# A change to a kernel

A Trainium2 kernel in raw Bass. Each change is traced through the code before it is run; then its result is given, and at the end why.

## The inputs

From the reference program:

~~~python
D_MODEL = 1024
BATCH = 1
SEQ = 512
DEPTH = 2
GRID_W = 64
CTX_LEN = 256
N_MOD = 9
D_FF = 2816
MACARON = 0.5
A_HEADS = 8
QK_NOPE = 64
QK_ROPE = 32
V_DIM = 64
Q_RANK = 384
KV_RANK = 256
A_WIDTH = A_HEADS * V_DIM
ATTN_SCALE = 1.0 / math.sqrt(QK_NOPE + QK_ROPE)
ROPE_BASE = 10000.0
Q_BLOCK = 128
CHUNK = 128
B_GROUPS = 4
B_GROUP_CH = 128
B_WIDTH = B_GROUPS * B_GROUP_CH
OFF_KV = Q_RANK
OFF_KR = Q_RANK + KV_RANK
OFF_B = OFF_KR + QK_ROPE
IN_E = OFF_B + 2 * B_WIDTH
CONV_W = 31
LN_EPS = 1e-5
RMS_EPS = 1e-6
ALPHA = (2 * DEPTH) ** 0.25
BETA = (8 * DEPTH) ** -0.25
N_EVEN = (DEPTH + 1) // 2
N_ODD = DEPTH // 2
_first_inputs = first_inputs
_narrow_inputs = first_inputs
DEPTH_2 = 1
GLA_HEADS = 4
GLA_DK = 128
GLA_DV = 128
GLA_RANK = 16
GLA_TAU = 16.0
GLA_CHUNK = 16
DIL_PATTERNS = ((128, 1), (512, 4), (2048, 16))
DIL_GROUPS = 3
DIL_HEADS = 4
DIL_DH = 128
DIL_BLOCK = 128
N_GROUPS = 4
EXPERTS_PER_GROUP = 8
N_EXPERTS = N_GROUPS * EXPERTS_PER_GROUP
TOP_K = 2
def setup_inputs(seed=0):
    out = dict(first_inputs(seed))
    for name, value in second_inputs(seed + 1).items():
        if name != "x":
            out[name + "_2"] = value
    return out
def setup_inputs(seed=0):
    import zlib
    import numpy as np
    out = dict(_drawn_inputs(seed))
    spreads = {}
    factors = {'gla_out_norm_g_2': 3.579,
     'dil_q_norm_g_2': 8.0,
     'dil_k_norm_g_2': 8.0,
     'b_branch_gate_2': 8.0,
     'b_router_group_2': 6.793,
     'b_router_expert_2': 6.36,
     'norm2_g_2': 2.827}
    for name, (base, spread) in spreads.items():
        noise = np.random.default_rng([zlib.crc32(name.encode()), seed]).standard_normal(out[name].shape)
        drawn = base * np.exp(spread * noise) if base else spread * noise
        out[name] = jnp.asarray(drawn.astype(out[name].dtype))
    for name, factor in factors.items():
        out[name] = (out[name] * factor).astype(out[name].dtype)
    return out
~~~

## The kernel

This version passes the check below. Parts that the changes do not touch are left out, as marked.

~~~python
import math
from contextlib import ExitStack
import concourse.bass as bass
from concourse import mybir
P = 128
ACT = mybir.ActivationFunctionType
ALU = mybir.AluOpType
AXX = mybir.AxisListType.X
F32 = mybir.dt.float32
F32R = mybir.dt.float32r
U32 = mybir.dt.uint32
I32 = mybir.dt.int32
D = 1024
KD = D // P
S = 512
# ... lines 16 to 19 left out
KF = FF // P
FG = 8
FGS, FREST = KF // FG, KF % FG
# ... lines 23 to 170 left out
def plan_weights(k):
# ... lines 172 to 179 left out
    def ffn_plan(l, s, extra=None):
# ... lines 181 to 196 left out
        w.plan(FGS, 0, group(0, FG), per=len(group_loads(FG, extra)))
        w.plan(0, len(group_loads(FREST, extra)), group(FGS, FREST), per=2 * len(group_loads(FG, extra)))
# ... lines 199 to 414 left out
def idle_products(k, pe, bank, n):
    for _ in range(n):
        pe.matmul(bank[:, 0:P], k.ident[:], k.ones[:], start=True, stop=True)
def unread(k):
    return k.PS[2][:, 7 * P:]
# ... lines 420 to 426 left out
def ffn_stage(k, name, l, s, idx, segments, extra=None, norm=None, gate=None):
# ... lines 428 to 433 left out
    with ExitStack() as st:
# ... lines 435 to 440 left out
        s_hi, s_lo, s_mod, s_xhi, s_xlo, s_tile, s_silu, s_mul, s_fhi, s_flo, s_scaled, s_add = (
# ... lines 442 to 450 left out
        cols = k.PS[3][:, T0:T0 + 144].rearrange("p (m w) -> p m w", w=2)
        block = st.enter_context(nc.Block())
        G, U, Y = k.PS[0:2], k.PS[2:4], k.PS[0:2]
        CREDIT = 2
        @block.sync
        def _(sp):
            def used(first, n):
                def of_load(i, r):
                    what, at = group_loads(n, extra)[r]
                    if what == "mod":
                        return s_acc, (i + first) * (A * KD * conds) + (at + 1) * KD * conds
                    return s_lo, (i + first) * CH + (at + 1)
                return of_load
            W.ahead(sp, lambda i, r: (s_lo, r + 1), used(0, FG), used(FGS, FREST))
        @block.gpsimd
        def _(pool):
            pool.wait_ge(s_mod, KD)
            for kk in range(KD):
                ins = pool.tensor_scalar(k.X[:, kk, 0:T], k.X[:, kk, 0:T], ALPHA, 0.0, ALU.mult, ALU.add)
            ins.then_inc(s_scaled, 1)
        @block.tensor
        def _(pe):
            def group(i, n):
                for c in range(n + 4):
                    pe.wait_ge(s_lo, i * CH + (c + 1))
                    rows = KD if c < n else n
                    hi, lo = wide(w_hi[:, c % 2, :], 256, rows), wide(w_lo[:, c % 2, :], 256, rows)
                    x_hi, x_lo = (h_hi, h_lo) if c < n else (f_hi, f_lo)
                    bank = (Y if c >= n else U if c % 2 else G)
                    def free(b):
                        f = 2 * (c // 2) + b
                        m = 2 * (c - n) + b
                        if c >= n and m < 2:
                            pe.wait_ge(s_silu, i * FG + (n - 1 + b))
                        elif c >= n or (c % 2 == 0 and f < 2):
                            pe.wait_ge(s_add, i * KD + ((m if c >= n else f) - 1 + CREDIT))
                        elif c % 2 == 0:
                            pe.wait_ge(s_silu, i * FG + (f - 1))
                        elif f >= 2:
                            pe.wait_ge(s_mul, i * FG + (f - 1))
                    def step(b, kk):
                        return split_product(pe, bank[b], hi[:, kk, b * P:(b + 1) * P], lo[:, kk, b * P:(b + 1) * P],
                                             x_hi[:, kk, :], x_lo[:, kk, :], halves, kk == 0, kk == rows - 1)
                    if c == 1 and gate:
                        pe.wait_ge(s_gate, 1)
                    if c in (0, n):
                        free(0)
                        free(1)
                        for kk in range(rows):
                            if c == 0:
                                pe.wait_ge(s_xlo, kk + 1)
                            else:
                                pe.wait_ge(s_flo, i * FG + (kk + 1))
                            for b in range(2):
                                ins = step(b, kk)
                                if kk == rows - 1:
                                    ins.then_inc(s_tile, 1)
                    else:
                        for b in range(2):
                            free(b)
                            for kk in range(rows):
                                ins = step(b, kk)
                            ins.then_inc(s_tile, 1)
                    if c >= n:
                        columns(i, n, range(c - 2 if c == n else c - 1, c))
                    elif c and c % 2 == 0:
                        pe.wait_ge(s_mul, i * FG + c)
                        columns(i, n, range(c - 2, c))
            def columns(i, n, steps):
                before = sum(extras_of(n, extra)[:steps[0]])
                for q in range(before, before + sum(extras_of(n, extra)[c] for c in steps)):
                    pe.wait_ge(s_acc, i * (A * KD * conds) + (q + 1) * KD * conds)
                    for half in range(2):
                        j = i * (2 * A) + (2 * (extra.first + q) + half)
                        for w in range(conds):
                            out = cols[:, j:j + 1, w] if isinstance(j, int) else cols[:, bass.ds(j, 1), w]
                            ins = pe.matmul(out, acc[:, q % slots, w, half * P:(half + 1) * P], k.ones[:, 0:1], start=True, stop=True)
                    ins.then_inc(s_col, 1)
            if gate:
                chosen, rows = gate
# ... lines 531 to 540 stand in the diff
                rows = KD if c < n or c >= CH else n
                raw = W.take_in_loop(act, i, 2 + group_loads(n, extra).index(("ffn", c)) if c > 1 or i else c, per)
                act.activation(w_hi[:, c % 2, 0:rows * 256], raw[:, 0:rows * 256], ACT.Copy).then_inc(s_hi, 1)
            def group(i, n, last=False):
                for c in range(n + 4):
                    if c < n:
                        for b in range(2):
                            f = 2 * (c // 2) + b
                            if c % 2 == 0:
                                act.wait_ge(s_tile, i * (2 * CH) + (2 * c + b + 1))
                                if f >= 2:
                                    act.wait_ge(s_flo, i * FG + (f - 1))
                                act.activation(tmp[:, b, :], G[b][:, 0:T], ACT.Silu).then_inc(s_silu, 1)
                            else:
                                act.wait_ge(s_mul, i * FG + (f + 1))
                                act.activation(f_hi[:, f, :], tmp[:, b, :], ACT.Copy).then_inc(s_fhi, 1)
                    if not last or c + 2 < n + 4:
                        act.wait_ge(s_tile, i * (2 * CH) + (2 * c + 2))
                        chunk_hi(i, c + 2, n)
            chunk_hi(0, 0, FG)
            def normed(kk):
                if norm:
                    act.wait_ge(s_nrm, kk + 1)
                    act.activation(k.X[:, kk, 0:T], k.X[:, kk, 0:T], ACT.Identity, scale=norm[0](kk), bias=norm[1](kk)).then_inc(s_xn, 1)
            normed(0)
            for kk in range(KD):
                if kk + 1 < KD:
                    normed(kk + 1)
                act.wait_ge(s_mod, kk + 1)
                act.activation(h_hi[:, kk, :], tmp[:, kk % 2, :], ACT.Copy).then_inc(s_xhi, 1)
            chunk_hi(0, 1, FG)
            with act.Fori(0, FGS) as i:
                group(i, FG)
            group(FGS, FREST, last=True)
        @block.vector
        def _(dve):
            def chunk_lo(i, c, n):
                rows = KD if c < n or c >= CH else n
                dve.wait_ge(s_hi, i * CH + (c + 1))
                raw = W.slot(2 + group_loads(n, extra).index(("ffn", c)) if c > 1 else c)
                dve.tensor_tensor(w_lo[:, c % 2, 0:rows * 256], raw[:, 0:rows * 256],
                                  w_hi[:, c % 2, 0:rows * 256].bitcast(F32), ALU.subtract).then_inc(s_lo, 1)
            def group(i, n, last=False):
                for c in range(n + 4):
                    for b in range(2):
                        f, m = 2 * (c // 2) + b, 2 * (c - n) + b
                        if c >= n:
                            dve.wait_ge(s_tile, i * (2 * CH) + (2 * c + b + 1))
                            for which, at, width in segments:
                                j = 24 * idx + 16 + m
                                ins = dve.scalar_tensor_tensor(k.X[:, m, at:at + width], Y[b][:, at:at + width], mod[:, which, j:j + 1],
                                                               k.X[:, m, at:at + width], ALU.mult, ALU.add)
                            ins.then_inc(s_add, 1)
                            if last and m:
                                running_sum(dve, k, T, m, lambda m: dve.wait_ge(s_add, i * KD + (m + 1 + CREDIT)), s_sum)
                        elif c % 2:
                            dve.wait_ge(s_silu, i * FG + (f + 1))
                            dve.wait_ge(s_tile, i * (2 * CH) + (2 * c + b + 1))
                            dve.tensor_tensor(tmp[:, b, :], tmp[:, b, :], U[b][:, 0:T], ALU.mult).then_inc(s_mul, 1)
                            dve.wait_ge(s_fhi, i * FG + (f + 1))
                            dve.tensor_tensor(f_lo[:, f, :], tmp[:, b, :], f_hi[:, f, :].bitcast(F32), ALU.subtract).then_inc(s_flo, 1)
                    before = sum(extras_of(n, extra)[:c])
                    for q in range(before, before + extras_of(n, extra)[c]):
                        modulation(i, n, q)
                    if not last or c + 2 < n + 4:
                        chunk_lo(i, c + 2, n)
            def modulation(i, n, q):
                w = wide(W.take_in_loop(dve, i, 2 + group_loads(n, extra).index(("mod", q)), per))
                done = i * (A * KD * conds) + q * KD * conds
                if q >= slots:
                    dve.wait_ge(s_col, i * A + (q - slots + 1))
                for kk in range(KD):
                    for x in range(conds):
                        out = acc[:, q % slots, x, :]
                        if kk == 0:
                            ins = dve.tensor_scalar(out, w[:, kk, :], k.cond[:, x, kk:kk + 1], None, ALU.mult)
                        else:
                            dve.wait_ge(s_acc, done + ((kk - 1) * conds + x + 1))
                            ins = dve.scalar_tensor_tensor(out, w[:, kk, :], k.cond[:, x, kk:kk + 1], out, ALU.mult, ALU.add)
                        ins.then_inc(s_acc, 1)
            dve.sem_inc(s_add, CREDIT)
# ... lines 622 to 652 left out
            with dve.Fori(0, FGS) as i:
                group(i, FG)
            group(FGS, FREST, last=True)
            if extra:
                dve.wait_ge(s_col, (FGS + 1) * A)
                finish_modulation(dve, lambda ins: chained(dve, s_ch, n, ins), k.mod[extra.layer], cols, k.b_mod(extra.layer),
                                  extra.first // 4, 9, conds)
        W.skip(2 + FGS * per + len(group_loads(FREST, extra)))
# ... lines 661 to 667 left out
class Boundary:
# ... lines 669 to 700 left out
    def pe_mean(self, pe, u):
        if u == 0 and self.idle["mean"]:
            self.wait_added(pe, KD - 2, u)
            idle_products(self.k, pe, self.bank(u, 2), self.idle["mean"])
        self.wait(pe, "summed", KD - 1, u)
        self.inc(pe.matmul(self.sums(u)[0], self.k.ones[:], self.k.x_sum[:, self.half(u)], start=True, stop=True), "mean", u)
    def pe_var(self, pe, u):
        idle_products(self.k, pe, self.bank(u, u), self.idle["var"][u])
# ... lines 709 to 892 left out
class Opening:
    def region(self, w, c):
        return w[:, SLOT * (c % 2):SLOT * (c % 2) + SLOT]
    def pe_head(self, pe, nb, during):
        k = self.k
        for u in range(2):
            for c in range(2):
# ... lines 900 to 903 left out
                if c == 0:
                    idle_products(k, pe, k.PS[0][:, 512 * u:], nb.idle["lo"][u])
# ... lines 906 to 914 left out
class Ffn(Opening):
    def __init__(self, k, st, name, l, s, idx, extra, bufs, base):
# ... lines 917 to 922 left out
        (self.s_hi, self.s_lo, self.s_mod, self.s_xhi, self.s_xlo, self.s_tile, self.s_silu, self.s_mul, self.s_fhi, self.s_flo, self.s_scaled,
         self.s_add) = (sem("weights_hi"), sem("weights_lo"), sem("modulated"), sem("h_hi"), sem("h_lo"), sem("tiles"), sem("silu"),
# ... lines 925 to 929 left out
        self.loads = 2 + FGS * self.per + len(group_loads(FREST, extra))
    CREDIT = 2
# ... lines 932 to 942 left out
    def sync(self, sp):
# ... lines 944 to 950 left out
        self.k.weights.ahead(sp, lambda i, r: (self.s_lo, r + 1), used(0, FG), used(FGS, FREST))
    def pe_columns(self, pe, i, n, steps):
        before = sum(extras_of(n, self.extra)[:steps[0]])
# ... lines 954 to 969 left out
    def pe_chunk(self, pe, i, n, c, x_ready=None):
        k = self.k
        G, U, Y = k.PS[0:2], k.PS[2:4], k.PS[0:2]
# ... lines 973 to 976 left out
        bank = (Y if c >= n else U if c % 2 else G)
        def free(b):
# ... lines 979 to 982 left out
            elif c >= n or (c % 2 == 0 and f < 2):
                pe.wait_ge(self.s_add, i * KD + ((m if c >= n else f) - 1 + self.CREDIT))
# ... lines 985 to 1013 left out
    def pe_tail(self, pe, nb, during):
        pe.wait_ge(self.s_silu, FGS * FG + FREST)
        for u in range(2):
            for j, t in enumerate(ORDER[u]):
                pe.wait_ge(self.s_lo, FGS * CH + (FREST + t + 1))
                hi, lo = (wide(self.tail_region(w, t), 256, FREST) for w in (self.w_hi, self.w_lo))
                for b in range(2):
# ... lines 1021 to 1024 left out
                    for kk in range(FREST):
                        if u == 0 and x == 0:
                            pe.wait_ge(self.s_flo, FGS * FG + (kk + 1))
# ... lines 1028 to 1036 left out
    def act_tail_hi(self, act, t):
        raw = self.raw(act, FGS, FREST + t, FREST)
        act.activation(self.tail_region(self.w_hi, t), raw[:, 0:FREST * 256], ACT.Copy).then_inc(self.s_hi, 1)
    def act_gate(self, act, i, c, halves=False):
        k = self.k
        for b in range(2):
            f = 2 * (c // 2) + b
            tmp = self.tmp[:, b, :]
            if c % 2 == 0:
# ... lines 1046 to 1048 left out
                G = by_bank(k.PS[b]) if halves else k.PS[b][:, 0:S]
                act.activation(split_halves(tmp) if halves else tmp, G, ACT.Silu).then_inc(self.s_silu, 1)
# ... lines 1051 to 1078 left out
    def dve_tail_lo(self, dve, t):
        dve.wait_ge(self.s_hi, FGS * CH + (FREST + t + 1))
        dve.tensor_tensor(self.tail_region(self.w_lo, t), self.slot(FGS, FREST + t, FREST)[:, 0:FREST * 256],
# ... lines 1082 to 1093 left out
    def dve_add(self, dve, i, n, c, summed=False):
        k = self.k
        for b in range(2):
# ... lines 1097 to 1099 left out
            dve.scalar_tensor_tensor(k.X[:, m, 0:S], k.PS[b][:, 0:S], self.mod[:, 0, j:j + 1], k.X[:, m, 0:S], ALU.mult, ALU.add).then_inc(self.s_add, 1)
            if summed and m:
                running_sum(dve, k, S, m, lambda m: dve.wait_ge(self.s_add, i * KD + (m + 1 + self.CREDIT)), self.s_sum)
    def dve_modulation(self, dve, i, n, c):
        before = sum(extras_of(n, self.extra)[:c])
# ... lines 1105 to 1138 left out
    def dve_finish(self, dve):
        dve.wait_ge(self.s_col, (FGS + 1) * self.A)
# ... lines 1141 to 1216 left out
class Convolution(Opening):
    def __init__(self, k, st, name, bufs, base, Y, out, tmp, diag):
        self.k, self.base, self.Y, self.out, self.tmp, self.diag = k, base, Y, out, tmp, diag
# ... lines 1220 to 1252 left out
    def pe_taps(self, pe, m):
# ... lines 1254 to 1258 left out
        for w in range(ON_PE[m]):
            n = self.first_diag[m] + w
            pe.wait_ge(self.s_diag, n + 1)
            pe.matmul(self.bank(m), self.diag[:, n % 8, :], self.Y[:, m, w:w + S], start=w == 0, stop=w == ON_PE[m] - 1).then_inc(self.s_tap, 1)
# ... lines 1263 to 1277 left out
    def dve_values(self, dve, c):
        for b in range(2):
# ... lines 1280 to 1282 left out
            out, gates, bank = self.Y[:, m, PAD:PAD + S], self.tmp[:, b, :], self.k.PS[2 + b][:, 0:S]
# ... lines 1284 to 1313 left out
    def dve_taps(self, dve, q, during):
# ... lines 1315 to 1319 left out
        for step in range(TAPS - min(ON_PE[m] for m in pair)):
            for m in pair:
# ... lines 1322 to 1324 left out
                x, out = self.Y[:, m, w:w + S], self.out[:, m, 0:S]
# ... lines 1326 to 1357 left out
class Halves:
# ... lines 1359 to 1380 left out
    def pe_half(self, pe, before, nb, u, during):
        for j, c in enumerate(self.ORDER[u]):
# ... lines 1383 to 1390 left out
            if j == 0:
                before.wait_added(pe, KD, u)
                idle_products(nb.k, pe, nb.bank(u, 0), before.idle["lo"][u])
# ... lines 1394 to 1399 left out
            for b in range(2):
                x = 2 * j + b
                if x >= 3:
                    if (u, x) == (0, 3):
                        idle_products(nb.k, pe, nb.bank(1, 0), 7)
# ... lines 1405 to 1444 left out
    def __init__(self, nb, gate, order, bank, following, first=0, done=None, free=(4, 6), sums=(3, 4, 1), adds=None):
        self.nb, self.gate, self.order, self.bank, self.following, self.first = nb, gate, order, bank, following, first
# ... lines 1447 to 1580 left out
        self.nb, self.following, self.after, self.order = nb, following, after, [list(range(KD))] * 2
# ... lines 1582 to 1611 left out
        nb, after = self.nb, self.after
# ... lines 1613 to 1628 left out
def trunk(k, room, operand, gates):
    nc, W = k.nc, k.weights
    with ExitStack() as st:
# ... lines 1632 to 1689 left out
        def _(pool):
            to_one.pool(pool)
            to_two.pool(pool)
            for edge in (conv.Y[:, :, 0:PAD], conv.Y[:, :, PAD + S:]):
# ... lines 1694 to 1701 left out
        def _(pe):
            idle_products(k, pe, k.PS[0], 14)
# ... lines 1704 to 1706 left out
            def through(stage, over):
                for c in range(2, FG + 4):
                    stage.pe_chunk(pe, 0, FG, c)
                with pe.Fori(1, FGS) as i:
                    stage.pe_group(pe, i, FG)
                for c in range(FREST):
                    stage.pe_chunk(pe, FGS, FREST, c)
                def in_tail(u, x, kk):
                    if stage.extra and (u, x, kk) == (0, 1, FREST - 1):
                        stage.pe_columns(pe, FGS, FREST, range(FREST - 2, FREST))
# ... lines 1717 to 1728 left out
            idle_products(k, pe, k.PS[0], 5)
        @block.scalar
        def _(act):
# ... lines 1732 to 1740 left out
            out.act_hi(act, 3)
            to_one.act(act)
            def through(stage, over):
                stage.act_group(act, 0, FG, first=True)
                with act.Fori(1, FGS) as i:
                    stage.act_group(act, i, FG)
                stage.act_group(act, FGS, FREST, tail=True)
                over.act(act)
            through(one, to_two)
            through(two, to_conv)
            conv.act_rest(act, lambda kk: n10.act_keep(act, kk))
            back.act_chunk(act, 0)
            act.wait_ge(conv.s_tile, 14)
            back.act_chunk(act, 1)
            to_back.act(act)
            to_three.act(act)
            through(three, to_last)
            last.act_out(act)
        @block.vector
        def _(dve):
            for stage in (one, two, three):
                dve.sem_inc(stage.s_add, stage.CREDIT)
            n01.columns(dve)
            out.dve_x(dve, 0)
            out.dve_first(dve, 0)
            out.dve_x(dve, 1)
            out.dve_first(dve, 1)
            for kk in range(2, KD):
                out.dve_x(dve, kk)
            out.dve_lo(dve, 1)
            out.dve_lo(dve, 2)
            for x in range(2):
                for u in range(2):
                    to_one.dve_add(dve, u, x)
            out.dve_lo(dve, 3)
            to_one.dve(dve)
            def through(stage, before, over):
                stage.dve_group(dve, 0, FG, first=True, between=lambda c: before.dve_keep(dve, c))
                with dve.Fori(1, FGS) as i:
                    stage.dve_group(dve, i, FG)
                stage.dve_group(dve, FGS, FREST, tail=True)
                def prepare():
                    if stage.extra:
                        stage.dve_finish(dve)
                    over.nb.columns(dve)
                over.dve(dve, prepare)
            through(one, to_one, to_two)
            through(two, to_two, to_conv)
            conv.dve_rest(dve, lambda: back.chunk_lo(dve, 1))
            cn.columns(dve)
            n10.wait_kept(dve)
            to_back.dve(dve)
            to_three.dve(dve, lambda: n11.columns(dve))
            through(three, to_three, to_last)
            n12.dve_keep(dve)
        W.skip(at[-1] - at[0])
def running_sum(dve, k, T, m, wait_tile, done):
    wait_tile(m)
    if m > 1:
        dve.wait_ge(done, m - 1)
    before = k.X[:, 0, 0:T] if m == 1 else k.x_sum[:, 0:T]
    dve.tensor_tensor(k.x_sum[:, 0:T], before, k.X[:, m, 0:T], ALU.add).then_inc(done, 1)
class Job:
    def __init__(self, pe, act=None, dve=None, chunk=None):
        self.pe, self.act, self.dve, self.chunk = pe, act, dve, chunk
class InputNorm:
    def __init__(self, k, st, segments, z, squares, idx):
        sb = lambda n, shape: st.enter_context(k.nc.sbuf_tensor(f"n00_{n}", shape, F32))
        self.k, self.segments, self.z, self.idx = k, segments, z, idx
        self.sq, self.ssq, self.R = *squares, sb("rstd", [P, T0])
        self.A, self.B = sb("scale", [P, 2, KD]), sb("shift", [P, 2, KD])
        self.AG, self.AB = sb("alpha_gain", [P, KD]), sb("alpha_shift", [P, KD])
        sem = lambda n: k.sem(f"n00_{n}")
        (self.s_mean, self.s_cen, self.s_sq, self.s_var, self.s_rs, self.s_root, self.s_cols, self.s_z, self.s_rescaled, self.s_chain,
         self.s_acc) = (
            sem("mean"), sem("centred"), sem("squared"), sem("var"), sem("rs"), sem("root"), sem("columns"), sem("scaled"), sem("rescaled"),
            sem("chain"), sem("square_sums"))
        self.mu, self.var = k.PS[0][:, 0:T0], k.PS[1][:, 0:T0]
    BY_DVE = 4
    def steps(self):
# ... lines 1821 to 1827 stand in the diff
        idle_products(self.k, pe, unread(self.k), 13)
        for kk in range(KD):
            pe.wait_ge(self.s_sq, kk + 1)
            ins = pe.matmul(self.var[:, 0:S], self.k.ones[:], self.sq[:, kk % 2, 0:S], start=kk == 0, stop=kk == KD - 1)
            if kk >= self.BY_DVE:
                ins = pe.matmul(self.var[:, S:T0], self.k.ones[:], self.sq[:, kk % 2, S:T0], start=kk == self.BY_DVE, stop=kk == KD - 1)
            ins.then_inc(self.s_var, 1)
            if kk == self.BY_DVE:
                pe.wait_ge(self.s_acc, self.BY_DVE - 1)
                pe.matmul(self.var[:, S:T0], self.k.ones[:], self.ssq, start=False, stop=False)
    def act(self, act):
        for kk in range(KD):
            act.wait_ge(self.s_cen, kk + 1)
            if kk >= 2:
                act.wait_ge(self.s_var, kk - 1)
                act.wait_ge(self.s_acc, min(max(1, kk - 2), self.BY_DVE - 1))
            act.activation(self.sq[:, kk % 2, :], self.k.X[:, kk, :], ACT.Square).then_inc(self.s_sq, 1)
        act.wait_ge(self.s_rs, 1)
        act.activation(self.R[:], self.R[:], ACT.Ln).then_inc(self.s_root, 1)
        act.wait_ge(self.s_root, 1)
        act.activation(self.R[:], self.R[:], ACT.Exp, scale=-0.5).then_inc(self.s_root, 1)
    def act_hi(self, act, x_hi, done):
        act.wait_ge(self.s_cols, 1)
        for i, (which, at, n, kk) in enumerate(self.steps()):
            act.wait_ge(self.s_z, i + 1)
            act.activation(x_hi[:, kk, at:at + n], self.z[:, kk % 2, at:at + n], ACT.Identity, bias=self.B[:, which, kk:kk + 1]).then_inc(done, 1)
    def dve_columns(self, dve):
        n = [0]
        link = lambda ins: chained(dve, self.s_chain, n, ins)
        gain, shift = (self.k.col[:, COLUMN[x]:COLUMN[x] + KD] for x in ("ln_g", "ln_b"))
        j = 24 * self.idx
        for which, _, _ in self.segments:
            of = lambda at: self.k.mod[0][:, which, at:at + KD]
            dve.tensor_tensor(self.A[:, which, :], gain, of(j + 8), ALU.mult)
            link(dve.tensor_tensor(self.B[:, which, :], shift, of(j + 8), ALU.mult))
            dve.tensor_tensor(self.B[:, which, :], self.B[:, which, :], of(j), ALU.add)
        dve.tensor_scalar(self.AG[:], gain, ALPHA, None, ALU.mult)
        link(dve.tensor_scalar(self.AB[:], shift, ALPHA, None, ALU.mult))
        dve.sem_inc(self.s_cols, 1)
    def dve_centre(self, dve):
        dve.wait_ge(self.s_mean, 1)
        for kk in range(KD):
            dve.scalar_tensor_tensor(self.k.X[:, kk, :], self.mu, -1.0 / D, self.k.X[:, kk, :], ALU.mult, ALU.add).then_inc(self.s_cen, 1)
            if 2 <= kk <= self.BY_DVE:
                self.dve_square_sum(dve, kk - 1)
        dve.wait_ge(self.s_var, KD)
        dve.tensor_scalar(self.R[:], self.var, 1.0 / D, LN_EPS, ALU.mult, ALU.add).then_inc(self.s_rs, 1)
    def dve_square_sum(self, dve, kk):
        dve.wait_ge(self.s_sq, kk + 1)
        if kk > 1:
            dve.wait_ge(self.s_acc, kk - 1)
        of = lambda m: self.sq[:, m % 2, S:T0]
        dve.tensor_tensor(self.ssq, of(0) if kk == 1 else self.ssq, of(kk), ALU.add).then_inc(self.s_acc, 1)
    def dve_scale(self, dve, i):
        which, at, n, kk = self.steps()[i]
        dve.scalar_tensor_tensor(self.z[:, kk % 2, at:at + n], self.k.X[:, kk, at:at + n], self.A[:, which, kk:kk + 1],
                                 self.R[:, at:at + n], ALU.mult, ALU.mult).then_inc(self.s_z, 1)
    def dve_lo(self, dve, x_hi, x_lo, s):
        dve.wait_ge(self.s_root, 2)
        self.dve_scale(dve, 0)
        for i, (which, at, n, kk) in enumerate(self.steps()):
            if i + 1 < len(self.steps()):
                if i >= 1:
                    dve.wait_ge(s.x_lo, i)
                self.dve_scale(dve, i + 1)
            dve.wait_ge(s.x_hi, i + 1)
            dve.scalar_tensor_tensor(x_lo[:, kk, at:at + n], self.z[:, kk % 2, at:at + n], self.B[:, which, kk:kk + 1],
                                     x_hi[:, kk, at:at + n].bitcast(F32), ALU.add, ALU.subtract).then_inc(s.x_lo, 1)
    def pool_keep(self, pool, s):
        pool.wait_ge(self.s_cols, 1)
        pool.wait_ge(s.x_lo, len(self.steps()))
        for kk in range(KD):
            x = self.k.X[:, kk, 0:S]
            pool.tensor_tensor(x, x, self.R[:, 0:S], ALU.mult).then_inc(self.s_rescaled, 1)
            pool.wait_ge(self.s_rescaled, kk + 1)
            pool.tensor_scalar(x, x, self.AG[:, kk:kk + 1], self.AB[:, kk:kk + 1], ALU.mult, ALU.add)
class Parts:
    def __init__(self, k, st, name, *sources, width=S, norm=None, ready=None, back=None):
        sb = lambda n, shape: st.enter_context(k.nc.sbuf_tensor(f"{name}_{n}", shape, F32R))
        self.width, self.norm = width, norm
# ... lines 1908 to 2012 left out
def product_stage(k, name, jobs, used=(), pool=None, dve_first=None, dve_last=None, loads=(), pe_needs_loads=True, parts=None, later_loads=(), tail=None, ahead=0, behind=0):
# ... lines 2014 to 2020 left out
    with ExitStack() as st:
# ... lines 2022 to 2075 left out
        def _(pe):
# ... lines 2077 to 2086 left out
            idle_products(k, pe, unread(k), ahead)
# ... lines 2088 to 2094 left out
            if behind:
                bank_free(pe, len(jobs))
                idle_products(k, pe, s.bank(len(jobs)), behind)
# ... lines 2098 to 2386 left out
def latent_attention(k, QT, KT, V, AB, P_hi, P_lo):
# ... lines 2388 to 2390 left out
    with ExitStack() as st:
# ... lines 2392 to 2404 left out
        def _(pe):
# ... lines 2406 to 2412 left out
            def turn(n):
                h, kt = divmod(n, NK)
                if kt == 0 and h in (0, HEADS - 1):
                    idle_products(k, pe, unread(k) if h == 0 else k.PS[0][:, 7 * P:], 5)
# ... lines 2417 to 2450 left out
            idle_products(k, pe, k.PS[0][:, 7 * P:], 4)
# ... lines 2452 to 2568 left out
        self.before = {g: sb(f"decay_before_in_{g}", [P, N]) for g in self.LEVELS}
# ... lines 2570 to 2908 left out
def dilated_scores(k, dil, shared, operand, OA):
# ... lines 2910 to 2915 left out
    with ExitStack() as st:
# ... lines 2917 to 2941 left out
        def _(pe):
            def scores(n):
                h, t = divmod(n, ST)
                for g in range(GROUPS):
                    j = GROUPS * n + g
                    if j == 4:
                        idle_products(k, pe, unread(k), 5)
# ... lines 2949 to 2986 left out
            idle_products(k, pe, unread(k), 4)
# ... lines 2988 to 3059 left out
def merge_branches(k, OG, OA, MX, operand, back):
    nc = k.nc
    b = norm_columns(k, "b_branch_gate_2")
    with ExitStack() as st:
        sb = lambda n, shape: st.enter_context(nc.sbuf_tensor(n, shape, F32))
        G, t1 = sb("branch_gates", [P, 2, 2, S]), sb("branch_tmp", [P, 2, S])
        parts = Parts(k, st, "merge", (OG, GH), (OA, GH), ready=operand, back=back)
        jobs, gate_job = [], {}
        for c in range(4):
            pair = (2 * c, 2 * c + 1)
            for x in range(2):
                w = parts.chunk()
                for m in pair:
                    def gate(act, bank, s, m=m, x=x):
                        if m >= 2:
                            act.wait_ge(s.dve, 4 * (m // 2 - 1) + m % 2 + 2 * x + 1)
                        return act.activation(G[:, m % 2, x, :], bank[:, 0:S], ACT.Sigmoid, bias=b(KD * x + m))
                    gate_job[m, x] = len(jobs)
                    jobs.append(Job(parts.product(w, m % 2, first=m == 0 and x == 0), act=gate, chunk=w))
            for x in range(2):
                w = parts.chunk(GH)
                for m in pair:
                    def mix(dve, bank, s, m=m, x=x):
                        dve.wait_ge(s.act, s.acts_before(gate_job[m, x]))
                        if x == 0:
                            return dve.tensor_tensor(MX[:, m, :], bank[:, 0:S], G[:, m % 2, 0, :], ALU.mult)
                        s.link(dve, dve.tensor_tensor(t1[:, m % 2, :], bank[:, 0:S], G[:, m % 2, 1, :], ALU.mult))
# ... lines 3087 to 3117 left out
def project_and_route(k, MX, XR, XG, gates, last_gates, pairs, ids, tokens):
# ... lines 3119 to 3121 left out
    with ExitStack() as st:
# ... lines 3123 to 3127 left out
        before, eid, gid = sb("rt_before", [P, P]), sb("rt_expert_ids", [P, EXPERTS]), sb("rt_gid", [P, EXPERTS])
# ... lines 3129 to 3135 left out
        hot, both, sel = sb("rt_hot", [P, 2, ST, EXPERTS]), sb("rt_both", [P, ST, EXPERTS]), sb("rt_sel", [P, 2, ST, EXPERTS])
# ... lines 3137 to 3145 left out
        s_whi, s_wlo, s_xhi, s_xlo, s_out, s_add, s_xg, s_sq, s_sum, s_ss, s_var, s_root, s_rt = (
# ... lines 3147 to 3153 left out
        bank = lambda m: k.PS[m % 4][:, 0:512]
# ... lines 3155 to 3178 left out
        def _(pe):
# ... lines 3180 to 3186 left out
            idle_products(k, pe, bank(0), 14)
            for m in range(KD):
                if m:
                    pe.wait_ge(s_wlo, m // 2 + PIECES)
                if m >= 4:
                    pe.wait_ge(s_add, m - 3)
# ... lines 3193 to 3234 left out
        def _(act):
# ... lines 3236 to 3249 left out
            for m in range(KD):
                act.wait_ge(s_add, m + 1)
# ... lines 3252 to 3272 left out
        def _(dve):
# ... lines 3274 to 3289 left out
            for m in range(KD):
                dve.wait_ge(s_out, m + 1)
                dve.tensor_tensor(k.X[:, m, 0:S], bank(m), k.X[:, m, 0:S], ALU.add).then_inc(s_add, 1)
# ... lines 3293 to 3388 left out
def experts(k, XR, XG, pairs, ids, tokens, gates, last_gates, out):
    nc = k.nc
    raw, landed = k.raw, k.raw_landed
    with ExitStack() as st:
# ... lines 3393 to 3419 left out
        XP, G, U, Y, HP = k.PS[0], k.PS[1][:, 0:512], k.PS[1][:, 512:1024], k.PS[2], k.PS[3][:, 0:512]
        XRT = lambda j: (k.PS[0][:, 0:512], k.PS[0][:, 512:], k.PS[3][:, 512:], G, U)[j % 5]
# ... lines 3422 to 3496 left out
        def _(pe):
# ... lines 3498 to 3524 left out
            def down(m, u, c):
# ... lines 3526 to 3530 left out
                for i in range(2):
                    f = 2 * (c % 2) + i
                    for half in range(2):
                        at = slice(512 * half, 512 * half + 512)
                        ins = three(Y[:, at], (h_hi[:, f, :], h_lo[:, f, :]), (hi[:, i, at], lo[:, i, at]), f == 0, f == 3)
                ins.then_inc(s_mm, 1)
            def step(m, u, more=True):
                pe.wait_ge(s_xl, m * 2 + (u + 1))
                pe.wait_ge(s_silu, m * 2 + u)
                up(G, m, u, GATE[0])
                turn_h(m, u)
                up(G, m, u, GATE[1])
# ... lines 3543 to 3554 left out
            idle_products(k, pe, G, 24)
            turn_x(0, 0)
            idle_products(k, pe, G, 8)
            pe.wait_ge(s_xl, 1)
            up(G, 0, 0, GATE[0])
            up(G, 0, 0, GATE[1], 3)
# ... lines 3561 to 3585 left out
        def _(act):
# ... lines 3587 to 3601 left out
            def silu(m, u):
# ... lines 3603 to 3605 left out
                act.activation(SL[:], G, ACT.Silu).then_inc(s_silu, 1)
# ... lines 3607 to 3610 left out
            def rows_out(m, u):
                act.wait_ge(s_mm, nth(m, u, DOWN[1]))
                act.wait_ge(s_free[(u + 1) % 2], m + (u - 1) // 2 + 1)
                act.activation(YS[:, (u + 1) % 2, :], Y[:], ACT.Copy).then_inc(s_ya, 1)
# ... lines 3615 to 3652 left out
            for at in (0, 512):
                act.activation(YS[:, 1, at:at + 512], Y[:, at:at + 512], ACT.Copy).then_inc(s_ya, 1)
# ... lines 3655 to 3729 left out
def build(nc, a, out, stop=None):
# ... lines 3731 to 3743 left out
    with ExitStack() as st:
# ... lines 3745 to 3755 left out
        k.PS = [st.enter_context(nc.psum_tensor(f"banks{i}", [P, 1024], F32)) for i in range(4)]
# ... lines 3757 to 3824 left out
~~~

## The check

Each version is built for the chip and then run in the instruction-level simulator with its race detector on. The run must end, and the outputs must be finite and agree with the reference within bounds. A version can fail by a data race, a semaphore race, a deadlock, NaN or inf, wrong values, a read of memory that it has not written, or a refusal by the build. The simulator fills memory that was never written with NaN and refuses most reads of bytes that still belong to an earlier tile.

## Change 1, to the kernel above

~~~diff
--- before.py
+++ after.py
@@ -531,10 +531,11 @@
                 for m in range(KD):
                     ins = pe.matmul(cols[:, 8 * (idx + 2) + m, :], rows[0:34, m * P:(m + 1) * P], chosen[0:34, :], start=True, stop=True)
                 ins.then_inc(s_gcol, 1)
-            idle_products(k, pe, G[0], 6)
             with pe.Fori(0, FGS) as i:
                 group(i, FG)
             group(FGS, FREST)
+            pe.wait_ge(s_add, FGS * KD + KD - 1 + CREDIT)
+            idle_products(k, pe, Y[0], 6)
         @block.scalar
         def _(act):
             def chunk_hi(i, c, n):
@@ -1821,7 +1822,6 @@
         return [(*segment, kk) for segment in self.segments for kk in range(KD)]
     def pe(self, pe):
         halves = ((0, S), (S, C))
-        idle_products(self.k, pe, unread(self.k), 5)
         for at, n in halves:
             ins = pe.matmul(self.mu[:, at:at + n], self.k.ones[:], self.k.x_sum[:, at:at + n], start=True, stop=True)
         ins.then_inc(self.s_mean, 1)
~~~

### Trace

1. Hunks in order.
 - `ffn_stage`, tensor queue, start: `idle_products(k, pe, G[0], 6)` goes. It wrote `PS[0][:, 0:128]` six times from `k.ident` and `k.ones`, with no semaphore.
 - `ffn_stage`, tensor queue, end: a wait on `s_add` for `FGS * KD + KD - 1 + CREDIT` comes after the last group, then six idle products into `Y[0]`, again `PS[0][:, 0:128]`.
 - `InputNorm.pe`: five idle products into `unread(self.k)`, that is `PS[2][:, 896:1024]`, go. The thirteen that follow the mean products stay.

2. Constants: D_FF 2816 / 128 gives KF = 22, so FGS = 2 and FREST = 6. KD = 8 and CREDIT = 2. The new wait value is 16 + 7 + 2 = 25.

3. Can `s_add` reach 25? `dve.sem_inc(s_add, CREDIT)` gives 2. Each group has four chunks with c >= n and two b's, with one `ins.then_inc(s_add, 1)` per m after the segment loop, so 8 per group. Group 0 ends at 10, group 1 at 18, and the last group runs 19 (m=0) to 26 (m=7). Value 25 is reached, exactly when m=6 completes.

4. Could waiting there deadlock? For m=6 VectorE needs `s_tile` at 2*12 + 2*9 + 1, taking CH = FG + 4 = 12 (its definition is left out, but c runs to n+3 = 11 in a full group). That increment is on a product of chunk 9 in the last group, issued before the new wait. VectorE also waits earlier for `s_hi`, `s_lo` chains and, in `modulation`, for `s_col`; these come from ScalarE or from `columns` calls that TensorE issues in order before the end. `running_sum` waits on `s_add` increments that VectorE itself has already issued. Nothing needs the idle products or anything behind them. No cycle.

5. Does 25 free the right tile? m = 2*(c-n)+b; m=6 is b=0, reading `Y[0]`, and m=7 is b=1, reading `Y[1]`. So at 25 all readers of `Y[0]` up to m=6 are finished. With two segments only the second carries the increment; both run on VectorE, whose queue the Trainium skill calls strict FIFO with the next operation held until the pipe empties, and the existing `free` waits use the same increment.

6. Could m=7 collide with the idle products? Each `PS` tensor is [128, 1024] F32, 4 KiB per partition, hence two 2 KiB banks. `Y[0]` is `PS[0]`, `Y[1]` is `PS[1]`. The Trainium skill raises a collision only for the same bank and quadrant, so a read of `PS[1]` beside a write to the first bank of `PS[0]` is clear. `running_sum` touches only `k.X` and `k.x_sum`. `finish_modulation` reads `cols`, in `PS[3]` from column T0.

7. Other accessors of `PS[0]`: ScalarE reads `G[b]` only for even c < n, and the tensor queue's `free` for Y already waits on those `s_silu` counts before overwriting. After chunk 8 it has no reads there. GpSimd only scales `k.X`.

8. Does the closing `start=True` wipe a live accumulation? Its six products clear the bits of bank 0 of `PS[0]`; that bank's last group was m=6, finished and consumed. The columns of `cols` are in another bank.

9. Does the removed opening write matter? Chunk 0 begins with `kk == 0` as start for both halves, after `free(0)` and `free(1)`, so the G tiles read by Silu are written by real products. No wait went with the removed line.

10. Nobody waits on the closing products. Later TensorE writes to `PS[0]` follow in order, matmuls starting and completing in program order; readers such as `dve_centre` of `self.mu` wait on `s_mean`, set by a later product. How `nc.Block` closes is not shown; `trunk` and `latent_attention` also print idle products into `PS[0]` with no increment, though that alone proves nothing.

11. `InputNorm.pe`: the removed products wrote a region named unread; `mu` is fully written by two start=True products over 0:512 and 512:768 from `x_sum`. Their ordering in front is unchanged as no wait was removed. The thirteen remaining start with start=True and need no earlier contents.

12. Operands: `Y[0][:, 0:P]`, `k.ident`, `k.ones` are the same shapes as before, a legal 128-column output.

13. Weighing: no fault found. The riskiest access is the closing write to `Y[0]` while VectorE may still process m=7; the wait for 25 closes it, since m=6 is the last read of that tensor. The residual doubt is only the unseen block end. The forecast is a pass.

Verdict before the run: it passes the check (chance of passing: 94 in 100).

### Result

The version passed the check.

## Why change 1 passed

A near version failed with a data race:

~~~text
PsumBankConflict: PSUM bank conflict (core 0): PE WRITE(banks0) and the earlier DVE READ(banks0) both use PSUM bank 0, partitions 0-31, and nothing orders them: the earlier instruction is DVE instruction #583 and engine PE is only synchronized with DVE instructions through #581.
[cut]
~~~

From that version to this one:

~~~diff
--- before.py
+++ after.py
@@ -535,5 +535,6 @@
                 group(i, FG)
             group(FGS, FREST)
-            idle_products(k, pe, G[0], 6)
+            pe.wait_ge(s_add, FGS * KD + KD - 1 + CREDIT)
+            idle_products(k, pe, Y[0], 6)
         @block.scalar
         def _(act):
~~~

The riskiest place is the six products into `Y[0]`, that is `PS[0]`, right after the last group, while VectorE may still be reading that tensor for m=6.

The code closes it with `pe.wait_ge(s_add, FGS * KD + KD - 1 + CREDIT)`. That is 16 + 7 + 2 = 25, and VectorE brings `s_add` to 2 + 16 + 7 = 25 with the increment on the last segment of m=6. Only m=7 remains, reading `Y[1]`, which is `PS[1]`.

The near version has `idle_products(k, pe, G[0], 6)` there with no such wait. `G` and `Y` are both `k.PS[0:2]`, so the target is the same; the wait is the difference that matters. The last `free` of the group, for m=7, waits for 16 + (7 - 1 + 2) = 24, which is m=5. The message says PE is synchronized with DVE through #581 while #583 still reads `banks0`; #583 is then an m=6 add: after m=5 the m=6 adds are the only VectorE reads of `PS[0]` left in the printed block.

The rule comes from the message and the PSUM page: a TensorE write and a VectorE read of one bank and quadrant must be ordered. The removed opening products carried no wait or increment, and the printed products that follow them open their banks with a start product.

On a chip. No chip run of this version is shown, and a pass in the simulator leaves that open.

The trace in hindsight. The forecast was right. Steps 3, 5 and 6 decide it: 25 is reached, it marks m=6, and m=7 reads another tensor. Step 4 is false in "`s_tile` at 2*12 + 2*9 + 1": with i = 2 the code gives 2*(2*12) + 2*9 + 1 = 67, which chunk 9's first product supplies, so its conclusion stands. Step 4 also lists `s_lo` among VectorE's waits; the printed VectorE lines only increment it, and TensorE waits for it. Step 5 is false in "the next operation held until the pipe empties": the VectorE page says an operation that is not held starts earlier; FIFO order and the increment on the last segment carry the argument. CH in step 4 and T0 in steps 6 and 11 rest on left-out lines. The doubt in step 10 over the end of the block is settled for the simulator only.

To carry over. When filler products on TensorE move behind a loop, find the last access to their PSUM bank by each other engine and check that a wait covers it; the loop's own bank-free waits can stop one tile short, as 24 against 25 here.
